# Gated short-convolution block between two RMS norms, with residual addition

A Trainium2 kernel in Tile, and a series of changes to it. Each change is traced through the code, then its result is given.

The kernel normalises eight 128-token tiles, projects them into four channel groups, convolves and gates them, projects back, normalises again and adds the input. Apart from pair 0, both projections are seven-product block multiplications, in part recursive; each fp32 operand is split by the scalar and vector engines into a high and a low float32r part, and three matmuls per block accumulate in PSUM. Weights, partial sums and loaded units pass through 36 shared `pg` pages, and the large split operands through seven `up` slots. GpSimd and the vector engine form block sums, the sync queue moves data, and `y_d`, `s_d` and `t_d` in DRAM carry intermediates to the output phase. Tile derives the semaphores from recorded reads and writes, and a slot passes on when all accesses to its old tile are done.

## The inputs

The reference program's inputs, by name, type and shape:

~~~text
x: float32 [1, 1024, 1024]
pre_norm: float32 [1, 1024]
post_norm: float32 [1, 1024]
sc_w_in: float32 [1, 1024, 8192]
sc_conv_w: float32 [1, 3, 2048]
sc_w_out: float32 [1, 2048, 1024]
ssd_w_in: float32 [0, 1024, 6176]
ssd_conv_w: float32 [0, 4, 4096]
ssd_conv_b: float32 [0, 4096]
ssd_dt_bias: float32 [0, 32]
ssd_a_log: float32 [0, 32]
ssd_d_skip: float32 [0, 32]
ssd_norm: float32 [0, 2048]
ssd_w_out: float32 [0, 2048, 1024]
~~~

## The kernel

This version passes the check below.

~~~python
from contextlib import ExitStack
import concourse.bass as bass
import concourse.tile as tile
from concourse import mybir
from concourse.masks import make_identity
from concourse._compat import with_exitstack
F32 = mybir.dt.float32
F32R = mybir.dt.float32r
BF16 = mybir.dt.bfloat16
AF = mybir.ActivationFunctionType
ALU = mybir.AluOpType
EPS = 1e-6
WARM = 14
PAGES = 36
DEEP = 3
LEAD = 7.0
@with_exitstack
def kernel_body(
    ctx: ExitStack,
    tc: tile.TileContext,
    x: bass.AP,
    pre_norm: bass.AP,
    post_norm: bass.AP,
    w_in: bass.AP,
    conv_w: bass.AP,
    w_out: bass.AP,
    out: bass.AP,
):
    nc = tc.nc
    P = 128
    _, L, D = x.shape
    CI = w_out.shape[1]
    NT = L // P
    NK = D // P
    NC = CI // P
    HB = 512
    NE = D // HB
    TAPS = conv_w.shape[1]
    KH = NK // 2
    TH = NT // 2
    Z, BG, CG, V = 0, 1, 2, 3
    assert L == 2 * HB and D == 2 * HB and NK == NT == 8
    xf = x.rearrange("b l d -> (b l) d")
    of = out.rearrange("b l d -> (b l) d")
    wiv = w_in[0].rearrange("(k p) n -> p k n", p=P)
    wov = w_out[0].rearrange("(c p) n -> p c n", p=P)
    const = ctx.enter_context(tc.tile_pool(name="const", bufs=1))
    small = ctx.enter_context(tc.tile_pool(name="small", bufs=2))
    up = ctx.enter_context(tc.tile_pool(name="up", bufs=7))
    pages = ctx.enter_context(tc.tile_pool(name="pages", bufs=PAGES))
    psum = ctx.enter_context(tc.tile_pool(name="psum", bufs=8, space=bass.MemoryType.PSUM))
    dram = ctx.enter_context(tc.tile_pool(name="dram", bufs=1, space=bass.MemoryType.DRAM))
    ctx.enter_context(tc.manual_schedule())
    def bank(name):
        return psum.tile([P, HB], F32, tag="bank", name=name)
    def page(name, dtype=F32, shape=(HB,)):
        return pages.tile([P, *shape], dtype, tag="pg", name=name, bufs=PAGES)
    def flat(t):
        return t.rearrange("p a b -> p (a b)")
    ident = const.tile([P, P], F32, tag="ident", name="ident")
    eps_t = const.tile([P, 1], F32, tag="eps_t", name="eps_t")
    cw = const.tile([P, TAPS * NC], F32, tag="cw", name="cw")
    CH = NC // 2
    SK = {"c": 0, "e": 1, "f": 2, "d": 3}
    TK = {"d": 0, "e": 1, "g": 2, "c": 3}
    y_d = dram.tile([P, NC, L], F32, tag="y_d", name="y_d")
    s_d = dram.tile([P, 4, CH, HB], F32, tag="s_d", name="s_d")
    t_d = dram.tile([P, 4, CH, HB], F32, tag="t_d", name="t_d")
    def rstd_start(ss, name, n=1):
        sd = small.tile([P, n], F32, tag=f"sd{n}", name=f"sd_{name}")
        nc.scalar.activation(sd, ss, AF.Sqrt, bias=eps_t)
        return sd, ss, name, n
    def rstd_finish(started, more=EPS):
        sd, ss, name, n = started
        def col(tag):
            return small.tile([P, n], F32, tag=f"{tag}{n}", name=f"{tag}_{name}")
        ve, r0, nt, hr, rs = (col(tag) for tag in ("ve", "r0", "nt", "hr", "rs"))
        nc.vector.tensor_scalar(ve, ss, more, None, op0=ALU.add)
        nc.vector.reciprocal(r0, sd)
        nc.vector.tensor_scalar(hr, r0, -0.5, None, op0=ALU.mult)
        if n == 1:
            nc.vector.scalar_tensor_tensor(nt, r0, ve, r0, op0=ALU.mult, op1=ALU.mult)
        else:
            nc.vector.tensor_mul(nt, r0, r0)
            nc.vector.tensor_mul(nt, nt, ve)
        nc.vector.scalar_tensor_tensor(rs, nt, 3.0, hr, op0=ALU.subtract, op1=ALU.mult)
        return rs
    PAIRS = [(c, tys) for c in range(NC) for tys in ((CG, V), (Z, BG))]
    raws, sums, wt = {}, {}, {}
    BLOCK = {"a": (0, 0), "b": (0, 1), "g": (1, 1)}
    def fetch(p, rows=(0, 1)):
        if p >= len(PAIRS):
            return
        c, tys = PAIRS[p]
        for n in rows:
            c0 = tys[n] * CI + c * P
            for k in (0, 1):
                if (p, n, k) not in raws:
                    raws[p, n, k] = page(f"raw_{p}_{n}{k}", shape=(KH, P))
                nc.sync.dma_start(raws[p, n, k], wiv[:, k * KH : (k + 1) * KH, c0 : c0 + P])
    def block(p, n, k):
        return flat(raws[p, n, k])
    def add_s(p, kinds):
        if p >= len(PAIRS):
            return
        for i in kinds:
            if i == "d":
                t = block(p, 1, 0)
                nc.gpsimd.tensor_sub(t, block(p, 0, 0), t)
            else:
                t = page(f"s{i}_{p}")
                if i == "e":
                    nc.gpsimd.tensor_add(t, block(p, 1, 0), block(p, 1, 1))
                elif i == "c":
                    nc.gpsimd.tensor_sub(t, sums[p, "e"], block(p, 0, 0))
                else:
                    nc.gpsimd.tensor_sub(t, block(p, 0, 1), sums[p, "c"])
            sums[p, i] = t
    def split(src, hi, lo):
        nc.scalar.copy(hi, src)
        nc.vector.tensor_sub(lo, src, hi.bitcast(F32))
    def split_w(p, kinds):
        if p >= len(PAIRS):
            return
        for i in kinds:
            hi, lo = (page(f"w{i}{h}_{p}", F32R) for h in "hl")
            split(block(p, *BLOCK[i]) if i in BLOCK else sums[p, i], hi, lo)
            wt[p, i] = hi, lo
    ORDER = "abcedfg"
    UH, UL = {}, {}
    def new_u(i):
        u = up.tile([P, 2, KH, HB], F32R, tag="u", name=f"u_{i}")
        UH[i], UL[i] = u[:, 0], u[:, 1]
    for i in ORDER[:-1]:
        new_u(i)
    banks = {}
    def product(p, i, ks=None):
        w = wt[p, i]
        which = {"b": "y", "e": "v", "f": "v"}.get(i, "x")
        first = i in "abe"
        if first and (p, which) not in banks:
            banks[p, which] = bank(f"p{which}_{p}")
        ps = banks[p, which]
        for k in range(KH) if ks is None else ks:
            hi, lo = (h[:, k * P : (k + 1) * P] for h in w)
            last = k == KH - 1
            nc.tensor.matmul(ps, lo, UH[i][:, k], start=first and k == 0, stop=False, skip_group_check=True)
            nc.tensor.matmul(ps, hi, UL[i][:, k], start=False, stop=False, skip_group_check=True)
            nc.tensor.matmul(ps, hi, UH[i][:, k], start=False, stop=last, skip_group_check=True)
    sn, cvs = {}, {}
    def snap(p, i):
        t = page(f"sn{i}_{p}")
        nc.scalar.copy(t, banks[p, "v" if i == "e" else "x"])
        sn[p, i] = t
    def tap(c, j):
        i = j * NC + c
        return cw[:, i : i + 1]
    def after(p, i):
        c = p // 2
        x_, v_ = banks[p, "x"], banks.get((p, "v"))
        if i in "ace":
            snap(p, i)
        if i == "b":
            t = sn[p, "a"]
            nc.vector.tensor_add(t, banks[p, "y"], t)
        elif i == "d":
            t = sn[p, "e"]
            nc.vector.tensor_add(t, x_, t)
            if p % 2:
                nc.gpsimd.tensor_mul(t, t, cvs[c][:, HB:])
        elif i == "f":
            t = sn[p, "c"]
            nc.vector.tensor_add(t, v_, t)
            if p % 2:
                nc.scalar.activation(t, t, AF.Silu)
                nc.gpsimd.tensor_mul(cvs[c][:, HB:], t, sn[p, "e"])
            else:
                nc.gpsimd.tensor_mul(gpad[:, TAPS - 1 + HB :], t, sn[p, "e"])
        elif i == "g":
            if p % 2:
                cv = cvs[c][:, :HB]
                nc.vector.tensor_mul(cv, x_, cv)
                nc.vector.tensor_mul(cv, cv, sn[p, "a"])
                y_done(c, cvs.pop(c))
            elif c < DEEP:
                start_conv(c)
    def start_conv(c, beside=lambda: None):
        nc.vector.tensor_mul(gpad[:, TAPS - 1 : TAPS - 1 + HB], banks[2 * c, "x"], sn[2 * c, "a"])
        conv(c, beside)
    done, far_y = {}, {}
    def y_done(c, cv):
        nc.sync.dma_start(y_d[:, c], cv)
        done[c] = cv
    def fetch_s(c):
        if c >= CH:
            ts = [page(f"s{e}_{c}") for e in (0, 1)]
            for e in (0, 1):
                nc.sync.dma_start(ts[e], y_d[:, c - CH, e * HB : (e + 1) * HB])
            far_y[c] = ts
    def add_y(c):
        if c < CH:
            cv = done.pop(c)
            t = page(f"s3_{c}")
            nc.vector.tensor_sub(t, cv[:, :HB], cv[:, HB:])
            nc.sync.dma_start(s_d[:, SK["d"], c], t)
        else:
            cv, (t0, t1) = done.pop(c), far_y.pop(c)
            t2 = page(f"s4_{c}")
            nc.vector.tensor_add(t1, t1, cv[:, HB:])
            nc.vector.tensor_sub(t0, t1, t0)
            nc.vector.tensor_sub(t2, cv[:, :HB], t0)
            for k, t in zip("cef", (t0, t1, t2)):
                nc.sync.dma_start(s_d[:, SK[k], c - CH], t)
    ts = {}
    def fetch_t(j):
        ts[j] = [page(f"t{n}_{j}") for n in range(4)]
        for n, t in enumerate(ts[j]):
            nc.sync.dma_start(t, wov[:, j + n // 2 * CH, n % 2 * HB : (n % 2 + 1) * HB])
    def add_t(j, steps=range(4)):
        t = ts[j]
        for n, a, b in [((1, 1, 0), (3, 3, 1), (0, 3, 0), (2, 2, 3))[n] for n in steps]:
            nc.vector.tensor_sub(t[n], t[a], t[b])
            nc.sync.dma_start(t_d[:, n, j], t[n])
    idle = small.tile([P, P], F32, tag="idle", name="idle", bufs=1)
    nc.vector.memset(idle, 0.0)
    nc.gpsimd.memset(eps_t, EPS)
    make_identity(nc, ident)
    mixed = ExitStack()
    head = ExitStack()
    hp = head.enter_context(tc.tile_pool(name="head", bufs=1, reuse_waits="tile"))
    xa = hp.tile([P, TH, D], F32, tag="xa", name="xa")
    bt = flat(xa).rearrange("p (q k l) -> p q k l", q=2, k=KH)
    xb = up.tile([P, TH, D], F32, tag="u", name="xb")
    xs = [xa[:, t] for t in range(TH)] + [xb[:, t] for t in range(TH)]
    rows = page("rows", shape=(2, P))
    grow, cw_rows = rows[:NK, 0], rows[: TAPS * NC, 1]
    junk = page("junk", BF16, (D,))
    sq = small.tile([P, NT], F32, tag="sq", name="sq", bufs=1)
    gcol = small.tile([P, NK], F32, tag="gcol", name="gcol", bufs=1)
    dg = page("dg", shape=(TH, P))
    def load_x(t):
        nc.sync.dma_start(xs[t], xf[t * P : (t + 1) * P, :])
    nc.scalar.dma_start(grow, pre_norm.rearrange("a (k p) -> (a k) p", p=P))
    for t in range(TH):
        load_x(t)
    raws[0, 0, 0] = page("raw_0_00", shape=(KH, P))
    warm = small.tile([P, 1], F32, tag="sd1", name="warm")
    nc.scalar.activation(warm, eps_t, AF.Sqrt)
    pw = bank("pw")
    def stir(n):
        for _ in range(n):
            nc.tensor.matmul(pw[:, :P], idle, idle, start=True, stop=True, skip_group_check=True)
    def square(t):
        out = block(0, 0, 0).bitcast(BF16) if t == 0 else junk
        nc.scalar.activation(out, xs[t], AF.Square, scale=D ** -0.5, accum_out=sq[:, t : t + 1])
    def square_v(t):
        nc.vector.scalar_tensor_tensor(
            flat(UL["e"][:, :2]), xs[t], 1.0 / D, xs[t], op0=ALU.mult, op1=ALU.mult, accum_out=sq[:, t : t + 1]
        )
    def pre_rstd(ts):
        return rstd_finish(rstd_start(sq[:, ts[0] : ts[-1] + 1], f"pre{ts[0]}", len(ts)))
    pk = {}
    def turn(k, t):
        if (k, t // TH) not in pk:
            pk[k, t // TH] = bank(f"pk_{k}_{t // TH}")
        dst = pk[k, t // TH][:, t % TH * P : (t % TH + 1) * P]
        src = xs[t][:, k * P : (k + 1) * P]
        if t < 2 or t < TH and k < KH:
            nc.tensor.matmul(dst, src, dg[:, t], start=True, stop=True, skip_group_check=True)
        else:
            nc.tensor.transpose(dst, src, ident)
    def col(k):
        return xb[:, :, k * P : (k + 1) * P]
    def by_tile(a):
        return a.rearrange("p (t l) -> p t l", t=TH)
    def high(i, kk, src, k):
        nc.scalar.activation(UH[i][:, kk], src, AF.Copy, scale=gcol[:, k : k + 1])
    def low(i, kk, src, k):
        nc.vector.scalar_tensor_tensor(
            UL[i][:, kk], src, gcol[:, k : k + 1], UH[i][:, kk].bitcast(F32), op0=ALU.mult, op1=ALU.subtract
        )
    plain_w = {}
    def high_plain(p, n):
        for k in (0, 1):
            plain_w[p, n, k] = [page(f"wn{n}{k}{h}_{p}", F32R) for h in "hl"]
            nc.scalar.copy(plain_w[p, n, k][0], block(p, n, k))
    def low_plain(p, n):
        for k in (0, 1):
            hi, lo = plain_w[p, n, k]
            nc.vector.tensor_sub(lo, block(p, n, k), hi.bitcast(F32))
    def plain(p, n, half, part, kks=range(4), first=None, last=None):
        i = "abef"[2 * half + part]
        if (p, n, half) not in banks:
            banks[p, n, half] = bank(f"pp_{p}_{n}_{half}")
        ps, w = banks[p, n, half], plain_w[p, n, part]
        first = part == 0 if first is None else first
        last = part == 1 if last is None else last
        for j, kk in enumerate(kks):
            hi, lo = (h[:, kk * P : (kk + 1) * P] for h in w)
            end = last and j == len(kks) - 1
            nc.tensor.matmul(ps, hi, UH[i][:, kk], start=first and j == 0, stop=False, skip_group_check=True)
            nc.tensor.matmul(ps, lo, UH[i][:, kk], start=False, stop=False, skip_group_check=True)
            nc.tensor.matmul(ps, hi, UL[i][:, kk], start=False, stop=end, skip_group_check=True)
    def plain_snap(p, n):
        t = page(f"sp{n}_{p}")
        nc.scalar.copy(t, banks[p, n, 0])
        sn[p, n] = t
    def plain_add(p, n):
        nc.vector.tensor_add(sn[p, n], banks[p, n, 1], sn[p, n])
    def rebuild(q, js=range(4)):
        for j in js:
            ks = slice(j, j + 1)
            i = "ab"[q]
            nc.gpsimd.tensor_add(bt[:, q, ks], UH[i][:, ks].bitcast(F32), UL[i][:, ks].bitcast(F32))
    stir(WARM)
    for t in range(TH):
        square(t)
        if t == 0:
            fetch(0)
            for t2 in range(TH, NT):
                load_x(t2)
            fetch(1)
            nc.sync.dma_start(cw_rows, conv_w[0].rearrange("t (c p) -> (t c) p", p=P))
        rs = pre_rstd([t])
        nc.vector.tensor_scalar(dg[:, t], ident, rs, None, op0=ALU.mult)
        for k in range(NK - 1 if t < 2 else KH):
            turn(k, t)
        late = xs[t][:, KH * P :]
        if t == 2:
            nc.gpsimd.tensor_scalar(late, late, rs, None, op0=ALU.mult)
        if t == 0:
            pg = pw[:, P : P + NK]
            nc.tensor.transpose(pg, grow, ident[:NK, :NK])
        if t == 1:
            nc.vector.tensor_copy(gcol, pg)
            stir(2)
    high_plain(0, 0)
    nc.scalar.activation(late, late, AF.Copy, scale=rs)
    low_plain(0, 0)
    def read_k(k):
        i, kk = "ab"[k // KH], k % KH
        high(i, kk, pk[k, 0], k)
        low(i, kk, pk[k, 0], k)
    for k in range(KH):
        read_k(k)
    high_plain(0, 1)
    low_plain(0, 1)
    fetch(2)
    for k in range(KH):
        plain(0, 0, 0, 0, [k], first=k == 0)
        for t in (2, 3) if k < KH - 1 else range(TH):
            turn(k + KH, t)
    read_k(4)
    square(TH)
    square_v(TH + 1)
    plain_snap(0, 0)
    plain(0, 1, 0, 0)
    for k in (5, 6, 7):
        read_k(k)
    plain_snap(0, 1)
    plain(0, 0, 0, 1)
    plain(0, 1, 0, 1)
    rebuild(0, [0, 1])
    square_v(TH + 3)
    split_w(1, "ba")
    square(TH + 2)
    rs2 = pre_rstd(list(range(TH, NT)))
    for j in range(TH):
        x2 = xs[TH + j]
        if j % 2:
            nc.vector.tensor_scalar(x2, x2, rs2[:, j : j + 1], None, op0=ALU.mult)
        else:
            nc.scalar.activation(x2, x2, AF.Copy, scale=rs2[:, j : j + 1])
    hold = small.tile([P, 1], F32, tag="hold", name="hold", bufs=1)
    nc.gpsimd.tensor_copy(hold, xs[NT - 1][:, :1])
    add_s(1, "ec")
    rebuild(0, [2, 3])
    add_s(1, "df")
    rebuild(1)
    pc = bank("pcw")
    nc.tensor.transpose(pc[:, : TAPS * NC], cw_rows, ident[: TAPS * NC, : TAPS * NC])
    nc.scalar.copy(cw, pc[:, : TAPS * NC])
    def turn2(kk):
        for k in (kk + KH, kk):
            for t in range(TH, NT):
                turn(k, t)
    def second(kk):
        t1, t2 = col(kk), col(kk + KH)
        p12, p22 = pk[kk, 1], pk[kk + KH, 1]
        g1, g2 = gcol[:, kk : kk + 1], gcol[:, kk + KH : kk + KH + 1]
        nc.vector.scalar_tensor_tensor(t1, by_tile(p12), g1, by_tile(bt[:, 0, kk]), op0=ALU.mult, op1=ALU.subtract)
        high("f", kk, p22, kk + KH)
        nc.vector.scalar_tensor_tensor(t2, by_tile(p22), g2, t1, op0=ALU.mult, op1=ALU.subtract)
        nc.scalar.copy(by_tile(UH["e"][:, kk]), t1)
        low("f", kk, p22, kk + KH)
        nc.vector.tensor_sub(by_tile(UL["e"][:, kk]), t1, by_tile(UH["e"][:, kk]).bitcast(F32))
    def plain_late(kk, part):
        for n in (0, 1):
            plain(0, n, 1, part, [kk], first=part == 1 and kk == 0, last=part == 0 and kk == KH - 1)
    product(1, "b", (0, 1))
    turn2(0)
    second(0)
    product(1, "b", (2, 3))
    sn[1, "a"] = page("sna_1")
    nc.scalar.copy(sn[1, "a"], banks[1, "y"])
    product(1, "a", (0, 1))
    turn2(1)
    second(1)
    product(1, "a", (2, 3))
    plain_late(0, 1)
    turn2(2)
    second(2)
    nc.vector.tensor_add(sn[1, "a"], banks[1, "x"], sn[1, "a"])
    plain_late(0, 0)
    plain_late(1, 1)
    turn2(3)
    second(3)
    split_w(1, "ce")
    plain_late(1, 0)
    for kk in (2, 3):
        for part in (1, 0):
            plain_late(kk, part)
    def cols4(q, j):
        ks = slice((q * KH + 2 * j) * P, (q * KH + 2 * j + 2) * P)
        return xb[:, :, ks].rearrange("p t (k l) -> p k t l", k=2)
    def halves(a, j):
        return a[:, 2 * j : 2 * j + 2].rearrange("p k (t l) -> p k t l", t=TH)
    def t_split(i, src):
        for j in range(2):
            hi, lo = (halves(u[i], j) for u in (UH, UL))
            split(src(j), hi, lo)
    def t_sub(q):
        for j in range(2):
            b, t2 = halves(bt[:, q], j), cols4(1, j)
            if q == 0:
                nc.vector.tensor_sub(b, t2, b)
            else:
                nc.vector.tensor_sub(b, b, t2)
    t_split("c", lambda j: cols4(1, j))
    t_sub(0)
    split_w(1, "df")
    t_split("d", lambda j: halves(bt[:, 0], j))
    product(1, "c")
    snap(1, "c")
    t_sub(1)
    new_u("g")
    product(1, "e")
    snap(1, "e")
    product(1, "d")
    split_w(1, "g")
    nc.vector.tensor_add(sn[1, "e"], banks[1, "x"], sn[1, "e"])
    t_split("g", lambda j: halves(bt[:, 1], j))
    product(1, "f")
    product(1, "g")
    split_w(2, "ab")
    plain_add(0, 0)
    plain_add(0, 1)
    nc.vector.tensor_add(sn[1, "c"], banks[1, "v"], sn[1, "c"])
    head.close()
    tmp = mixed.enter_context(tc.tile_pool(name="tmp", bufs=1, reuse_waits="tile"))
    gpad = tmp.tile([P, TAPS - 1 + L], F32, tag="gpad", name="gpad")
    nc.gpsimd.memset(gpad[:, : TAPS - 1], 0.0)
    add_s(2, "ecdf")
    fetch(3)
    def conv(c, beside=lambda: None):
        cv = tmp.tile([P, L], F32, tag="cv", name=f"cv_{c}")
        nc.scalar.activation(cv, gpad[:, :L], AF.Copy, scale=tap(c, 0))
        beside()
        for j in range(1, TAPS):
            nc.vector.scalar_tensor_tensor(
                cv, gpad[:, j : j + L], tap(c, j), cv, op0=ALU.mult, op1=ALU.add
            )
        cvs[c] = cv
    def first_chunk(i):
        if i == "":
            g = gpad[:, TAPS - 1 : TAPS - 1 + HB]
            nc.scalar.copy(g, banks[0, 0, 0])
            nc.vector.tensor_mul(g, banks[0, 1, 0], g)
            nc.vector.tensor_mul(gpad[:, TAPS - 1 + HB :], sn[0, 0], sn[0, 1])
        elif i == "a":
            conv(0)
            nc.gpsimd.tensor_mul(cvs[0][:, HB:], cvs[0][:, HB:], sn[1, "e"])
        elif i == "c":
            cv = cvs[0]
            nc.scalar.activation(sn[1, "c"], sn[1, "c"], AF.Silu)
            nc.scalar.activation(sn[1, "a"], sn[1, "a"], AF.Silu)
            nc.gpsimd.tensor_mul(cv[:, HB:], cv[:, HB:], sn[1, "c"])
        elif i == "d":
            cv = cvs.pop(0)
            nc.vector.tensor_mul(cv[:, :HB], banks[1, "x"], cv[:, :HB])
            nc.vector.tensor_mul(cv[:, :HB], sn[1, "a"], cv[:, :HB])
            y_done(0, cv)
    HH, KQ = HB // 2, KH // 2
    deep, deep_w = {}, {}
    def deep_parts(ks):
        for k in ks:
            deep[k] = page(f"deep{k}")
            nc.gpsimd.tensor_add(deep[k], UH["b"][:, k].bitcast(F32), UL["b"][:, k].bitcast(F32))
    def deep_subs(ks):
        for k in ks:
            (b11, b12), (b21, b22) = ((t[:, :HH], t[:, HH:]) for t in (deep[k], deep[k + KQ]))
            nc.gpsimd.tensor_sub(b12, b12, b11)
            nc.gpsimd.tensor_sub(b22, b22, b12)
            nc.gpsimd.tensor_sub(b11, b22, b11)
            nc.gpsimd.tensor_sub(b21, b21, b22)
    DEEP_U = {"c'": (KQ, HH), "d'": (0, 0), "g'": (KQ, 0), "e'": (0, HH)}
    def deep_split(i):
        k0, l0 = DEEP_U[i]
        ls = slice(l0, l0 + HH)
        if i != "e'":
            deep[i] = [tmp.tile([P, KQ, HH], F32R, tag="ub", name=f"u{i[0]}{h}_deep", bufs=6) for h in "hl"]
        for k in range(KQ):
            if i == "e'":
                hi, lo = UH["b"][:, k, ls], UL["b"][:, k, ls]
            else:
                hi, lo = (t[:, k] for t in deep[i])
            split(deep[k0 + k][:, ls], hi, lo)
    def deep_sums(c, part):
        (a11, a12), (a21, a22) = ((t[:, :HH], t[:, HH:]) for t in (block(p, 0, 1) for p in (2 * c, 2 * c + 1)))
        t = page(f"ds{part}_{c}")
        deep[c, part] = t
        if part == 0:
            nc.gpsimd.tensor_add(t[:, :HH], a21, a22)
            nc.gpsimd.tensor_sub(t[:, HH:], t[:, :HH], a11)
        else:
            nc.gpsimd.tensor_sub(t[:, :HH], a11, a21)
            nc.gpsimd.tensor_sub(t[:, HH:], a12, deep[c, 0][:, HH:])
    DEEP_W = {"a'": (0, 0), "b'": (0, HH), "e'": (1, 0), "c'": (1, HH), "d'": (2, 0), "f'": (2, HH), "g'": (3, 0)}
    def deep_prep(c, i):
        n = DEEP_W[i][0]
        if (c, n) in deep_w:
            return
        if n == 3:
            w = page(f"dw{n}_{c}", F32R, (2, HH))
            hi, lo, src = w[:, 0], w[:, 1], block(2 * c + 1, 0, 1)[:, HH:]
        else:
            hi, lo = (page(f"dw{n}{h}_{c}", F32R) for h in "hl")
            src = deep.pop((c, n - 1)) if n else block(2 * c, 0, 1)
        split(src, hi, lo)
        deep_w[c, n] = hi, lo
    def deep_product(c, i):
        n, off = DEEP_W[i]
        which = {"b'": "y'", "e'": "v'", "f'": "v'"}.get(i, "x'")
        first = i in ("a'", "b'", "e'")
        if first:
            banks[c, which] = bank(f"p{which[0]}2_{c}")
        ps = banks[c, which][:, :HH]
        for k in range(KQ):
            hi, lo = (h[:, off + k * P : off + (k + 1) * P] for h in deep_w[c, n])
            if i in deep:
                uh, ul = (t[:, k] for t in deep[i])
            else:
                kk, l0 = {"a'": (k, 0), "b'": (k + KQ, 0), "e'": (k, HH), "f'": (k + KQ, HH)}[i]
                uh, ul = (u["b"][:, kk, l0 : l0 + HH] for u in (UH, UL))
            nc.tensor.matmul(ps, lo, uh, start=first and k == 0, stop=False, skip_group_check=True)
            nc.tensor.matmul(ps, hi, ul, start=False, stop=False, skip_group_check=True)
            nc.tensor.matmul(ps, hi, uh, start=False, stop=k == KQ - 1, skip_group_check=True)
    DEEP_C = {"a'": ("x'", 0, 0), "b'": ("y'", 0, 0), "c'": ("x'", 0, 1), "f'": ("v'", 0, 1),
              "e'": ("v'", 1, 1), "d'": ("x'", 1, 1), "g'": ("x'", 1, 0)}
    def deep_after(c, i):
        which, row, half = DEEP_C[i]
        t = sn[2 * c + row, "a"][:, half * HH : (half + 1) * HH]
        nc.vector.tensor_add(t, banks[c, which][:, :HH], t)
        if i == "d'":
            start_conv(c, lambda: odd_t(2 * c + 1, [2]))
    OUT = [(i, h) for i in ORDER for h in (0, 1)]
    UNITS = [(side, i, h) for i, h in OUT if i != "b" for side in "uy"]
    CQ = CH // 2
    fetched, OP = [], {}
    def load_unit(side, i, h):
        js = slice(h * CQ, (h + 1) * CQ)
        far = slice(CH + h * CQ, CH + (h + 1) * CQ)
        if side == "u":
            plain_u = {"a": wov[:, js, :HB], "b": wov[:, far, :HB], "f": wov[:, far, HB:]}
            src = plain_u[i] if i in plain_u else t_d[:, TK[i], js]
        else:
            plain_y = {"a": y_d[:, js, :HB], "b": y_d[:, far, :HB], "g": y_d[:, far, HB:]}
            src = plain_y[i] if i in plain_y else s_d[:, SK[i], js]
        r = [page(f"r{side}_{i}{h}{k}") for k in range(CQ)]
        for k in range(CQ):
            nc.sync.dma_start(r[k], src[:, k])
        return r
    def fetch_unit():
        n = len(fetched)
        if n < len(UNITS):
            fetched.append(load_unit(*UNITS[n]))
    def split_unit():
        n = len(OP)
        if n >= len(UNITS):
            return
        side, i, h = UNITS[n]
        OP[side, i, h] = split_pages(fetched[n], f"{side}_{i}{h}")
    def split_pages(src, name):
        t = up.tile([P, 2, CQ, HB], F32R, tag="u", name=f"o{name}")
        for k in range(CQ):
            split(src[k], t[:, 0, k], t[:, 1, k])
        return t
    bu, by = {}, {}
    FB, SB = slice(0, HH), slice(HH, HB)
    def out_t(ks):
        for k in ks:
            b0, b1 = bu[0][k], bu[1][k]
            if k == 0:
                bu["cd"] = []
                bu["x"] = [page(f"t4_b{j}") for j in range(CQ // 2)]
            t = page(f"t23_b{k}")
            bu["cd"].append(t)
            nc.gpsimd.tensor_sub(b0[:, SB], b0[:, SB], b0[:, FB])
            nc.gpsimd.tensor_sub(t[:, FB], b1[:, SB], b0[:, SB])
            nc.gpsimd.tensor_sub(t[:, SB], t[:, FB], b0[:, FB])
            x = bu["x"][k // 2][:, k % 2 * HH : (k % 2 + 1) * HH]
            nc.gpsimd.tensor_sub(x, b1[:, FB], t[:, FB])
    def out_s(ks, kinds):
        for k in ks:
            a0, a1 = by[0][k], by[1][k]
            if kinds == "d":
                nc.gpsimd.tensor_sub(a0[:, SB], a0[:, FB], a0[:, SB])
                continue
            if k == 0:
                by["ec"] = []
                by["x"] = [page(f"s4_b{j}") for j in range(CQ // 2)]
            t = page(f"s12_b{k}")
            by["ec"].append(t)
            x = by["x"][k // 2][:, k % 2 * HH : (k % 2 + 1) * HH]
            nc.gpsimd.tensor_sub(t[:, SB], a1[:, SB], a0[:, SB])
            nc.gpsimd.tensor_add(t[:, FB], t[:, SB], a0[:, FB])
            nc.gpsimd.tensor_sub(x, a1[:, FB], t[:, SB])
    OUT_A = {"a'": ("A1", 0), "d'": ("A1", HH), "b'": ("A2", 0), "g'": ("A2", HH), "e'": ("A3", 0), "c'": ("A3", HH)}
    OUT_B = {"a'": ("B1", 0), "e'": ("B1", HH), "b'": ("B2", 0), "f'": ("B2", HH), "c'": ("B3", 0), "d'": ("B3", HH)}
    ob_w = {}
    def out_split(n):
        if n == "X":
            t = up.tile([P, 2, 2, CQ, HH], F32R, tag="u", name="ox_b")
            for z, src in enumerate((by["x"], bu["x"])):
                for j in range(CQ // 2):
                    split(flat2(src[j]), t[:, z, 0, 2 * j : 2 * j + 2], t[:, z, 1, 2 * j : 2 * j + 2])
            ob_w[n] = t
        else:
            src = {"A1": (by, 0), "A2": (by, 1), "A3": (by, "ec"), "B1": (bu, 0), "B2": (bu, 1), "B3": (bu, "cd")}[n]
            ob_w[n] = split_pages(src[0][src[1]], f"{n}_b")
    def flat2(t):
        return t.rearrange("p (a b) -> p a b", b=HH)
    END = len(PAIRS) - 1
    TODO = {p: j for j, p in enumerate([8, 10, 12, 13, 14, 15, 16, 17])}
    def odd_t(p, steps):
        if p % 2 and p in TODO:
            add_t(TODO[p], steps)
    slots = [("a", 2), ("b", 2)]
    for p in range(2, len(PAIRS)):
        q = p + 1
        more = p // 2 >= DEEP
        sub = {"c": "a'", "e": "b'", "f": "c'", "a": "e'"} if p % 2 == 0 else {"c": "f'", "e": "d'", "f": "g'"}
        for i in "cedf":
            slots.append((i, p))
            if more and i in sub:
                slots.append((sub[i], p // 2))
        if q <= END:
            slots.append(("a", q))
            if more and p % 2 == 0:
                slots.append((sub["a"], p // 2))
            if q // 2 < DEEP:
                slots.append(("b", q))
        slots.append(("g", p))
    UNDER = {
        ("c", 2 * DEEP - 2): lambda: deep_parts([0]),
        ("e", 2 * DEEP - 2): lambda: deep_parts([2]),
        ("d", 2 * DEEP - 2): lambda: deep_parts([1]),
        ("f", 2 * DEEP - 2): lambda: deep_parts([3]),
        ("g", 2 * DEEP - 2): lambda: deep_subs([0]),
        ("c", 2 * DEEP - 1): lambda: deep_subs([1]),
        ("a", 2 * DEEP): lambda: (deep_split("c'"), deep_split("e'")),
        ("g", 2 * DEEP - 1): lambda: deep_split("d'"),
        ("c", 2 * DEEP): lambda: deep_split("g'"),
    }
    at, t = [], 0.0
    for i, _ in slots:
        at.append(t)
        t += 0.72 if i[1:] else 2.72
    at.append(t)
    ready = [2]
    def prepare(n):
        while ready[0] < len(slots) and at[ready[0]] < at[n + 1] + LEAD:
            i, p = slots[ready[0]]
            if i[1:]:
                deep_prep(p, i)
            elif (p, i) not in wt:
                split_w(p, i)
            ready[0] += 1
    first_chunk("")
    for n, (i, p) in enumerate(slots):
        if i[1:]:
            deep_product(p, i)
            prepare(n)
            deep_after(p, i)
            if i == "f'":
                odd_t(2 * p + 1, [0, 1])
            elif i == "g'":
                nc.scalar.activation(sn[2 * p + 1, "a"], sn[2 * p + 1, "a"], AF.Silu)
                odd_t(2 * p + 1, [3])
            continue
        product(p, i)
        prepare(n)
        after(p, i)
        q, prev = p + 1, p // 2 - 1
        if p == 2:
            first_chunk(i)
        if i == "c":
            if p % 2 and p // 2 < DEEP:
                nc.scalar.activation(sn[p, "a"], sn[p, "a"], AF.Silu)
            if p % 2 == 0 and p in TODO:
                fetch_t(TODO[p])
            if p % 2 == 0 and p > 2:
                fetch_s(prev)
            if p % 2 == 0 and p // 2 >= DEEP:
                deep_sums(p // 2, 1)
        elif i == "e":
            add_s(q, "ec")
        elif i == "d":
            if p + 2 <= END:
                fetch(p + 2)
            add_s(q, "d")
            if p in TODO and p % 2 == 0:
                add_t(TODO[p])
            if p % 2 == 0 and p > 2:
                add_y(prev)
        elif i == "f":
            add_s(q, "f")
            if p == 2:
                add_y(0)
        elif i == "g":
            if p % 2 and q <= END and q // 2 >= DEEP:
                deep_sums(q // 2, 0)
        elif i == "a":
            if p % 2 and p in TODO:
                fetch_t(TODO[p])
        if DEEP < NC and (i, p) in UNDER:
            UNDER[i, p]()
        if p == END - 1 and i in "cd":
            fetch_unit()
        if p == END:
            if i in "acdg":
                split_unit()
            if i in "ac":
                fetch_unit()
            if i in "ce":
                bu["ce".index(i)] = load_unit("u", "b", "ce".index(i))
            if i == "d":
                by[0] = load_unit("y", "b", 0)
                out_t([0, 1])
            elif i == "f":
                fetch_s(NC - 1)
                out_t([2, 3])
            elif i == "g":
                by[1] = load_unit("y", "b", 1)
                out_s(range(CQ), "d")
                out_s(range(CQ), "s")
    mixed.close()
    p2 = ctx.enter_context(tc.tile_pool(name="p2", bufs=1, reuse_waits="tile"))
    fetch_unit()
    fetch_unit()
    gpost = [page(f"gpost{e}") for e in range(NE)]
    for e in range(NE):
        nc.sync.dma_start(gpost[e], post_norm[:, e * HB : (e + 1) * HB].broadcast_to([P, HB]))
    acc = p2.tile([P, 2, TH, HB], F32, tag="acc", name="acc")
    jk = p2.tile([P, HB], BF16, tag="jk", name="jk")
    so = small.tile([P, NT, NE], F32, tag="so", name="so", bufs=1)
    C11, C12 = ([acc[:, j, q] for q in range(TH)] for j in range(2))
    C22 = []
    xr = {}
    ob = {}
    def out_mm(i, h, q):
        which = "v" if i in "ef" else "x"
        if (which, q) not in ob:
            ob[which, q] = bank(f"po_{which}{q}")
        ps, u, y = ob[which, q], OP["u", i, h], OP["y", i, h]
        for k in range(CQ):
            hi, lo = (y[:, z, k, q * P : (q + 1) * P] for z in (0, 1))
            first, last = i in "abe" and h == 0 and k == 0, h == 1 and k == CQ - 1
            nc.tensor.matmul(ps, lo, u[:, 0, k], start=first, stop=False, skip_group_check=True)
            nc.tensor.matmul(ps, hi, u[:, 1, k], start=False, stop=False, skip_group_check=True)
            nc.tensor.matmul(ps, hi, u[:, 0, k], start=False, stop=last, skip_group_check=True)
    def halves_of(t):
        q = t % TH
        return (C11[q], C12[q]) if t < TH else (ob["x", q], C22[q])
    def norm_square(t, e):
        nc.scalar.activation(jk, halves_of(t)[e], AF.Square, scale=D ** -0.5, accum_out=so[:, t, e : e + 1])
    def load_res(t):
        xr[t] = [page(f"xr{t}{e}") for e in range(NE)]
        for e in range(NE):
            nc.sync.dma_start(xr[t][e], xf[t * P : (t + 1) * P, e * HB : (e + 1) * HB])
    def store(t, e, src):
        nc.sync.dma_start(of[t * P : (t + 1) * P, e * HB : (e + 1) * HB], src)
    sums_of = {}
    def early_half(t):
        e = 0 if t < TH else 1
        norm_square(t, e)
        o = halves_of(t)[e]
        nc.vector.tensor_mul(o, o, gpost[e])
        sums_of[t] = small.tile([P, 1], F32, tag="ss", name=f"ss_{t}", bufs=NT)
        nc.vector.tensor_scalar(sums_of[t], so[:, t, e : e + 1], EPS, None, op0=ALU.add)
    def finish(t):
        early = 0 if t < TH else 1
        late = 1 - early
        o, r = halves_of(t), xr[t]
        gl = gpost[late]
        ss, sl = sums_of[t], so[:, t, late : late + 1]
        sd = small.tile([P, 1], F32, tag="sd1", name=f"sd_post{t}")
        nc.scalar.activation(sd, sl, AF.Sqrt, bias=ss)
        if t < TH:
            rs = rstd_finish((sd, sl, f"post{t}", 1), ss)
            z = o[late]
            nc.vector.scalar_tensor_tensor(z, z, rs, gl, op0=ALU.mult, op1=ALU.mult)
            nc.gpsimd.tensor_add(z, z, r[late])
        else:
            z = page(f"gx{t}")
            nc.vector.tensor_mul(z, o[late], gl)
            rs = rstd_finish((sd, sl, f"post{t}", 1), ss)
            nc.vector.scalar_tensor_tensor(z, z, rs, r[late], op0=ALU.mult, op1=ALU.add)
            store(t, late, z)
        nc.vector.scalar_tensor_tensor(o[early], o[early], rs, r[early], op0=ALU.mult, op1=ALU.add)
        store(t, early, o[early])
        if t < TH:
            store(t, late, z)
    def combine(i, q):
        x_, v_ = ob["x", q], ob.get(("v", q))
        if i == "a":
            nc.scalar.copy(C11[q], x_)
        elif i == "c":
            nc.scalar.copy(C12[q], x_)
        elif i == "e":
            C22.append(page(f"c22_{q}"))
            nc.scalar.copy(C22[q], v_)
        elif i == "d":
            nc.vector.tensor_add(C22[q], x_, C22[q])
            early_half(q + TH)
        elif i == "f":
            nc.vector.tensor_add(C12[q], v_, C12[q])
            norm_square(q, 1)
        else:
            norm_square(q + TH, 0)
    def finish_row(t):
        finish(t)
        if t + 2 < NT:
            load_res(t + 2)
    def small_mm(i):
        which = {"b'": "y'", "e'": "v'", "f'": "v'"}.get(i, "x'")
        first = i in ("a'", "b'", "e'")
        if first:
            ob[which] = bank(f"pb_{which[0]}")
        if i in OUT_A:
            n, a0 = OUT_A[i]
            yh, yl = (ob_w[n][:, z, :, a0 : a0 + HH] for z in (0, 1))
        else:
            yh, yl = (ob_w["X"][:, 0, z] for z in (0, 1))
        if i in OUT_B:
            n, b0 = OUT_B[i]
            uh, ul = (ob_w[n][:, z, :, b0 : b0 + HH] for z in (0, 1))
        else:
            uh, ul = (ob_w["X"][:, 1, z] for z in (0, 1))
        for j in (0, 1):
            ps = ob[which][:, j * HH : (j + 1) * HH]
            for k in range(CQ):
                hi, lo = (y[:, k, j * P : (j + 1) * P] for y in (yh, yl))
                start, stop = first and j == 0 and k == 0, k == CQ - 1
                nc.tensor.matmul(ps, lo, uh[:, k], start=start, stop=False, skip_group_check=True)
                nc.tensor.matmul(ps, hi, ul[:, k], start=False, stop=False, skip_group_check=True)
                nc.tensor.matmul(ps, hi, uh[:, k], start=False, stop=stop, skip_group_check=True)
    def small_add(i):
        which, row, half = DEEP_C[i]
        t = acc[:, 0, 2 * row : 2 * row + 2, half * HH : (half + 1) * HH]
        nc.vector.tensor_add(t, flat2(ob[which]), t)
    def product_b():
        for i in ("a'", "b'", "e'", "c'", "d'", "f'", "g'"):
            small_mm(i)
            small_add(i)
            if i == "b'":
                out_split("X")
            elif i in ("e'", "c'", "d'", "f'"):
                split_unit()
                fetch_unit()
            if i in ("f'", "g'"):
                for q in (0, 1) if i == "f'" else (2, 3):
                    early_half(q)
    for i in ("A1", "B1"):
        out_split(i)
    add_y(NC - 1)
    out_split("A2")
    for n, (i, h) in enumerate(OUT[:-2]):
        if i == "b":
            if h == 0:
                product_b()
            continue
        if (i, h) == ("f", 0):
            load_res(0)
            load_res(1)
        for q in range(TH):
            out_mm(i, h, q)
        if i == "a":
            if h == 0:
                out_split("B2")
                out_split("A3")
                fetch_unit()
        else:
            for _ in "uy":
                split_unit()
                fetch_unit()
        if h == 1:
            for q in range(TH):
                combine(i, q)
                if i == "f" and q > 0:
                    finish_row(q - 1)
            if i == "a":
                out_split("B3")
    finish_row(TH - 1)
    assert len(OP) == len(UNITS)
    for q in range(TH):
        for h in (0, 1):
            out_mm("g", h, q)
        combine("g", q)
        finish_row(q + TH)
_INS = ["x", "pre_norm", "post_norm", "sc_w_in", "sc_conv_w", "sc_w_out"]
def kernel(**inputs):
    import numpy as np
    import concourse.bacc as bacc
    from concourse.bass_utils import run_bass_kernel_spmd
    nc = bacc.Bacc("TRN2", target_bir_lowering=False, num_devices=1)
    arrays, args = {}, []
    for name in _INS:
        a = np.ascontiguousarray(inputs[name])
        arrays[f"in_{name}"] = a
        args.append(
            nc.dram_tensor(f"in_{name}", a.shape, mybir.dt.from_np(a.dtype), kind="ExternalInput").ap()
        )
    shape = arrays["in_x"].shape
    args.append(nc.dram_tensor("out_0", shape, F32, kind="ExternalOutput").ap())
    with tile.TileContext(nc) as tc:
        kernel_body(tc, *args)
    r = run_bass_kernel_spmd(nc, [arrays], core_ids=[0])
    return r.results[0]["out_0"]
~~~

## The check

Each version is built for the chip and then run in the instruction-level simulator with its race detector on. The run must end, and the outputs must be finite and agree with the reference within bounds. A version can fail by a data race (a PSUM bank conflict among them), a semaphore race, a deadlock, NaN or inf, wrong values, a read of memory that it has not written, or a refusal by the build. The simulator fills memory that was never written with NaN and refuses most reads of bytes that still belong to an earlier tile. Tile gives a tile its slot at its first write; tiles of one tag take their slots in the order in which the code first writes them, while other ready work may be reordered; a deadlock over slots is found when the kernel is built.

## Change 1, to the kernel above

~~~diff
--- before.py
+++ after.py
@@ -622,9 +622,9 @@
             t = page(f"s12_b{k}")
             by["ec"].append(t)
             x = by["x"][k // 2][:, k % 2 * HH : (k % 2 + 1) * HH]
-            nc.gpsimd.tensor_sub(t[:, SB], a1[:, SB], a0[:, SB])
-            nc.gpsimd.tensor_add(t[:, FB], t[:, SB], a0[:, FB])
-            nc.gpsimd.tensor_sub(x, a1[:, FB], t[:, SB])
+            nc.vector.tensor_sub(t[:, SB], a1[:, SB], a0[:, SB])
+            nc.vector.tensor_add(t[:, FB], t[:, SB], a0[:, FB])
+            nc.vector.tensor_sub(x, a1[:, FB], t[:, SB])
     OUT_A = {"a'": ("A1", 0), "d'": ("A1", HH), "b'": ("A2", 0), "g'": ("A2", HH), "e'": ("A3", 0), "c'": ("A3", HH)}
     OUT_B = {"a'": ("B1", 0), "e'": ("B1", HH), "b'": ("B2", 0), "f'": ("B2", HH), "c'": ("B3", 0), "d'": ("B3", HH)}
     ob_w = {}
~~~

The three operations in `out_s` that fill the `s12_b` and `s4_b` pages move from `nc.gpsimd` to `nc.vector`. Two things are to be checked: whether the `pg` slots those pages take are freed without any instruction queued later on the vector engine, and whether the vector reads of `a0[:, SB]` are ordered after the GpSimd subtraction that rewrites it.

`TODO` numbers the `t_d` chunks 0 to 7, so `CH` is 8, `CQ` is 4, and each `load_unit` fills four `pg` pages. When `out_s(range(CQ), "s")` is reached, the pages that a later line still reads are `bu[0]`, `bu[1]`, `by[0]` and `by[1]` (16), `bu["cd"]` (4), `bu["x"]` (2) and the pair in `far_y` (2), which is 24. Four `s12_b` and two `s4_b` pages make 30 of `PAGES = 36`. Every other holder, such as the weight pages of `product(END, "g")`, has its last reader earlier in the code. No slot here needs a vector instruction from behind these.

`out_s(range(CQ), "d")` stands before `out_s(range(CQ), "s")`, and both name the page `by[0][k]`. Tile records the read after the GpSimd write and makes the vector engine wait on its semaphore. That write needs only the `by[0]` load. The operand `a1` comes from `y_d`, whose last chunk depends on a `cv` product earlier on the vector queue. Both waits end, and the arithmetic is unchanged.

Verdict: it passes the check.

Result: the version passed the check.

## Change 2, on top of change 1

~~~diff
--- before.py
+++ after.py
@@ -737,23 +737,25 @@
             UNDER[i, p]()
         if p == END - 1 and i in "cd":
             fetch_unit()
+        if p == END - 1 and i in "df":
+            bu["df".index(i)] = load_unit("u", "b", "df".index(i))
         if p == END:
             if i in "acdg":
                 split_unit()
             if i in "ac":
                 fetch_unit()
             if i in "ce":
-                bu["ce".index(i)] = load_unit("u", "b", "ce".index(i))
+                out_t(([0, 1], [2, 3])["ce".index(i)])
             if i == "d":
                 by[0] = load_unit("y", "b", 0)
-                out_t([0, 1])
             elif i == "f":
                 fetch_s(NC - 1)
-                out_t([2, 3])
             elif i == "g":
                 by[1] = load_unit("y", "b", 1)
+                out_split("B2")
+                out_split("B1")
                 out_s(range(CQ), "d")
-                out_s(range(CQ), "s")
+                out_split("A1")
     mixed.close()
     p2 = ctx.enter_context(tc.tile_pool(name="p2", bufs=1, reuse_waits="tile"))
     fetch_unit()
@@ -881,10 +883,6 @@
             if i in ("f'", "g'"):
                 for q in (0, 1) if i == "f'" else (2, 3):
                     early_half(q)
-    for i in ("A1", "B1"):
-        out_split(i)
-    add_y(NC - 1)
-    out_split("A2")
     for n, (i, h) in enumerate(OUT[:-2]):
         if i == "b":
             if h == 0:
@@ -897,8 +895,10 @@
             out_mm(i, h, q)
         if i == "a":
             if h == 0:
-                out_split("B2")
+                out_s(range(CQ), "s")
+                out_split("A2")
                 out_split("A3")
+                add_y(NC - 1)
                 fetch_unit()
         else:
             for _ in "uy":
~~~

The `bu` loads, `out_t` and the splits `B2`, `B1`, `A1` move earlier, while `out_s(range(CQ), "s")`, `A2` and `add_y(NC - 1)` move after the first `out_mm` group. Two things are to be checked: whether every `up` and `pg` slot is freed by work that does not wait on its next holder, and whether `add_y(NC - 1)` reads `cv` before `acc` overwrites its memory and writes `s_d` before its loads.

The seven `up` slots hold `u_a` to `u_g`. Their last readers are the `END` products `a`, `c`, `e`, `d`, `f`, `g` and the last `f'`: seven releases for four `split_unit` calls plus `B2`, `B1` and `A1`. The `out_mm("a", 0, q)` calls release two slots for `A2` and `A3`; `h` of 1 releases two for `B3` and `X`. The `pg` peak follows `out_t([2, 3])`: `bu` 8, `t23_b` and `t4_b` 6, two unsplit units 8, weights for `d`, `f`, `g` 6, deep weights 3, `sn` 4. That is 35 of 36, and all other holders have earlier readers.

`add_y(NC - 1)` reads `cv` twice on the vector engine after the first `out_mm` group. The first write to `acc` is `nc.scalar.copy(C11[q], x_)` after the second group, and it waits for the release of `cv`, which covers both reads. Neither read waits on `combine`.

The stores fill chunk 7 of `s_d`. The one earlier load from it, `("y", "c", 0)`, takes chunks 0 to 3; `("y", "c", 1)` is fetched later, in `product_b`, and waits on the recorded stores.

Verdict: it passes the check.

Result: the version passed the check.

## Change 3, on top of change 2

~~~diff
--- before.py
+++ after.py
@@ -614,7 +614,7 @@
         for k in ks:
             a0, a1 = by[0][k], by[1][k]
             if kinds == "d":
-                nc.gpsimd.tensor_sub(a0[:, SB], a0[:, FB], a0[:, SB])
+                nc.vector.tensor_sub(a0[:, SB], a0[:, FB], a0[:, SB])
                 continue
             if k == 0:
                 by["ec"] = []
@@ -622,9 +622,9 @@
             t = page(f"s12_b{k}")
             by["ec"].append(t)
             x = by["x"][k // 2][:, k % 2 * HH : (k % 2 + 1) * HH]
-            nc.vector.tensor_sub(t[:, SB], a1[:, SB], a0[:, SB])
-            nc.vector.tensor_add(t[:, FB], t[:, SB], a0[:, FB])
-            nc.vector.tensor_sub(x, a1[:, FB], t[:, SB])
+            nc.gpsimd.tensor_sub(t[:, SB], a1[:, SB], a0[:, SB])
+            nc.gpsimd.tensor_add(t[:, FB], t[:, SB], a0[:, FB])
+            nc.gpsimd.tensor_sub(x, a1[:, FB], t[:, SB])
     OUT_A = {"a'": ("A1", 0), "d'": ("A1", HH), "b'": ("A2", 0), "g'": ("A2", HH), "e'": ("A3", 0), "c'": ("A3", HH)}
     OUT_B = {"a'": ("B1", 0), "e'": ("B1", HH), "b'": ("B2", 0), "f'": ("B2", HH), "c'": ("B3", 0), "d'": ("B3", HH)}
     ob_w = {}
~~~

In `out_s`, the in-place subtraction on `a0[:, SB]` moves to `nc.vector`, and the three operations filling `s12_b` and `s4_b` move to `nc.gpsimd`. Two things are to be checked: whether the GpSimd reads and the `A1` split see `a0[:, SB]` after the vector write, and whether the `s12_b` and `s4_b` pages get `pg` slots without a circular wait across the engine queues.

`out_s(range(CQ), "d")` writes `a0[:, SB]` on the vector engine, and `out_split("A1")` is the next line. Its `split` reads the whole page, first in `nc.scalar.copy`, then in a vector subtraction. The GpSimd reads come later still, after the four `out_mm("a", 0, q)` calls. All name the page `by[0][k]`, so Tile records each as a read after the vector write and supplies the wait. The write itself needs only the `by[0]` load, issued at `("d", END)`.

When the GpSimd operations are reached, `B2` and `B1` have been the last readers of `bu[0]` and `bu[1]`. The `pg` pages with readers still to come are `by` 8, `bu["cd"]` 4, `bu["x"]` 2, `far_y` 2, the two units fetched after `mixed.close()` 8, and `gpost` 2, which is 26. Four `s12_b` and two `s4_b` pages make 32 of 36.

GpSimd then waits for the `by` loads and the four vector writes, all earlier in the code. `A3` waits for GpSimd, on the scalar and vector queues, and GpSimd waits for nothing of `A3` or after it. No circle closes.

Verdict: it passes the check.

Result: the version passed the check.

## Change 4, to the kernel above

~~~diff
--- before.py
+++ after.py
@@ -614,7 +614,7 @@
         for k in ks:
             a0, a1 = by[0][k], by[1][k]
             if kinds == "d":
-                nc.gpsimd.tensor_sub(a0[:, SB], a0[:, FB], a0[:, SB])
+                nc.vector.tensor_sub(a0[:, SB], a0[:, FB], a0[:, SB])
                 continue
             if k == 0:
                 by["ec"] = []
~~~

The in-place subtraction on `a0[:, SB]` in `out_s` moves from `nc.gpsimd` to `nc.vector`, leaving the later `s12_b` and `s4_b` operations on GpSimd. Two things are to be checked: whether the GpSimd reads of `a0[:, SB]` wait for the vector write, and whether the vector queue can wait there for the `by[0]` load without holding back work that this load needs.

At `("g", END)`, `out_s(range(CQ), "d")` comes first and now writes `a0[:, SB]` on the vector engine. `out_s(range(CQ), "s")` then reads that same slice of `by[0][k]` on GpSimd, once for `t[:, SB]`. The page is one tile, so Tile records a read after a write across two engines and gives GpSimd a semaphore wait. The `A1` split, after both calls, is ordered behind the write in the same way.

The vector subtraction waits for `by[0] = load_unit("y", "b", 0)`, issued at `("d", END)`. With `CQ` at 4 it reads chunks 8 to 11 of `y_d`, which `y_done` stored several channels before, and needs four `pg` slots. Pages held there for later readers are `bu` 8, one unsplit unit 4, weights for `f` and `g` 4, one deep weight page and three `sn` pages, which is 20; the load makes 24 of 36.

All other slots are freed by work written before that load, so before the subtraction on the vector queue. The load needs nothing behind the waiting instruction, and the wait ends.

Verdict: it passes the check.

Result: the version passed the check.

## Change 5, to the kernel above

~~~diff
--- before.py
+++ after.py
@@ -861,7 +861,7 @@
             ps = ob[which][:, j * HH : (j + 1) * HH]
             for k in range(CQ):
                 hi, lo = (y[:, k, j * P : (j + 1) * P] for y in (yh, yl))
-                start, stop = first and j == 0 and k == 0, k == CQ - 1
+                start, stop = first and k == 0, k == CQ - 1
                 nc.tensor.matmul(ps, lo, uh[:, k], start=start, stop=False, skip_group_check=True)
                 nc.tensor.matmul(ps, hi, ul[:, k], start=False, stop=False, skip_group_check=True)
                 nc.tensor.matmul(ps, hi, uh[:, k], start=False, stop=stop, skip_group_check=True)
~~~

In `small_mm`, for the products `a'`, `b'` and `e'`, the first matmul of each column half `j` now carries `start`, where before only the one for `j == 0` did. Two things are to be checked: whether the `j == 0` columns of `x'` and `v'` keep their written-bits for the later products that accumulate there, and whether the `j == 0` sums remain intact in the bank until `small_add` reads them.

`ob[which]` is one bank of 512 fp32 columns, and `ps` takes columns 0 to 255 for `j` of 0 and 256 to 511 for `j` of 1. The Trainium skill, page "PSUM — Partial Sum Buffer", states that a first matmul clears the written-bits of the whole 2 KiB bank in the quadrants it writes, and that a later matmul overwrites where a bit is clear. In `a'` and `e'`, twelve matmuls finish for `j` of 0; then the start for `j` of 1 clears their bits. Nothing sets them again before the next product, so the bits are lost.

Only bits are cleared, so the sums stay and `small_add("a'")` and `small_add("e'")` read them correctly. The next product does the damage. `c'` carries no start, and its first matmul on columns 0 to 255 of `x'` replaces the `a'` sum; `f'` replaces the `e'` sum in `v'`.

`DEEP_C["c'"]` is `("x'", 0, 1)`, so the `j` of 0 half goes to `acc[:, 0, 0, 256:512]`. Output rows 0 to 127, columns 256 to 511, lack those terms; `d'` and `g'` spoil tile 2 likewise.

Verdict: it gives wrong values.

Result: the version gave wrong values.

~~~text
output 0 (1, 1024, 1024): relative error 1.531e-01 (under 2e-2 is asked for); farthest at (0, 0, 430): 4.895094871520996 for -0.24527239799499512
~~~

## Change 6, on top of change 2

~~~diff
--- before.py
+++ after.py
@@ -66,6 +66,9 @@
     y_d = dram.tile([P, NC, L], F32, tag="y_d", name="y_d")
     s_d = dram.tile([P, 4, CH, HB], F32, tag="s_d", name="s_d")
     t_d = dram.tile([P, 4, CH, HB], F32, tag="t_d", name="t_d")
+    CQ = CH // 2
+    tb_d = dram.tile([P, 2, CQ, HB], F32, tag="tb_d", name="tb_d")
+    tx_d = dram.tile([P, CQ, HB // 2], F32, tag="tx_d", name="tx_d")
     def rstd_start(ss, name, n=1):
         sd = small.tile([P, n], F32, tag=f"sd{n}", name=f"sd_{name}")
         nc.scalar.activation(sd, ss, AF.Sqrt, bias=eps_t)
@@ -74,16 +77,15 @@
         sd, ss, name, n = started
         def col(tag):
             return small.tile([P, n], F32, tag=f"{tag}{n}", name=f"{tag}_{name}")
-        ve, r0, nt, hr, rs = (col(tag) for tag in ("ve", "r0", "nt", "hr", "rs"))
+        ve, r0, nt, rs = (col(tag) for tag in ("ve", "r0", "nt", "rs"))
         nc.vector.tensor_scalar(ve, ss, more, None, op0=ALU.add)
         nc.vector.reciprocal(r0, sd)
-        nc.vector.tensor_scalar(hr, r0, -0.5, None, op0=ALU.mult)
         if n == 1:
             nc.vector.scalar_tensor_tensor(nt, r0, ve, r0, op0=ALU.mult, op1=ALU.mult)
         else:
             nc.vector.tensor_mul(nt, r0, r0)
             nc.vector.tensor_mul(nt, nt, ve)
-        nc.vector.scalar_tensor_tensor(rs, nt, 3.0, hr, op0=ALU.subtract, op1=ALU.mult)
+        nc.vector.scalar_tensor_tensor(rs, nt, 3.0, r0, op0=ALU.subtract, op1=ALU.mult)
         return rs
     PAIRS = [(c, tys) for c in range(NC) for tys in ((CG, V), (Z, BG))]
     raws, sums, wt = {}, {}, {}
@@ -614,7 +616,7 @@
         for k in ks:
             a0, a1 = by[0][k], by[1][k]
             if kinds == "d":
-                nc.gpsimd.tensor_sub(a0[:, SB], a0[:, FB], a0[:, SB])
+                nc.vector.tensor_sub(a0[:, SB], a0[:, FB], a0[:, SB])
                 continue
             if k == 0:
                 by["ec"] = []
~~~

It declares DRAM tiles `tb_d` and `tx_d`, defines `CQ` earlier, drops `hr` from `rstd_finish` so that `r0` multiplies `nt - 3.0`, and moves the `a0[:, SB]` subtraction to `nc.vector`. Two things are to be checked: whether the `a0[:, SB]` write precedes the `A1` split and later `out_s` reads, and whether `rs` has the sign and scale that its users expect.

`out_s(range(CQ), "d")` writes `a0[:, SB]` on the vector engine directly before `out_split("A1")`, and `out_s(range(CQ), "s")` follows after the first `out_mm` group. All name `by[0][k]`, so Tile orders both readers behind the write. `tb_d` and `tx_d` are never accessed, and `CQ` keeps its value.

In `rstd_finish`, `r0` is the reciprocal of the square root and `nt` is `r0 * ve * r0`, close to 1. The last line computes `(nt - 3.0) * r0`, about -2 times `r0`. The version it starts from multiplied by `hr`, which is -0.5 times `r0`, and so reached `r0` itself. Now `rs` has the wrong sign and twice the size.

Through `dg`, `late` and `rs2` every token tile is scaled by -2, and so are all four projections. The gated row becomes -8 times `Silu(-2Z)`, `BG` and the convolution of `CG` times `V`, and `Silu` is not linear. In `finish` the normalised row is multiplied by another -2 before `r` is added. The residual thus receives a doubled row built from `Silu(-2Z)` instead of `Silu(Z)`, and the output values are wrong.

Verdict: it gives wrong values.

Result: the version gave wrong values.

~~~text
output 0 (1, 1024, 1024): relative error 1.755e+00 (under 2e-2 is asked for); farthest at (0, 235, 35): -10.563275337219238 for 2.091355800628662
~~~
